# A change to a kernel

A Trainium2 kernel in raw Bass. Each change is traced through the code before it is run; then its result is given, and at the end why.

## The inputs

From the reference program:

~~~python
D_MODEL = 2048
BATCH = 1
SEQ = 512
DEPTH = 1
D_MIX = D_MODEL
WIDTH_A = D_MIX // 2
WIDTH_B = D_MIX - WIDTH_A
CHUNK = 128
HEADS_A = 8
DH_A = WIDTH_A // HEADS_A
HEADS_B = 16
DH_B = WIDTH_B // HEADS_B
Q_BLOCK = 128
EPS = 1e-6
SPLIT_SIZES = (WIDTH_A, WIDTH_A, WIDTH_A, WIDTH_B, WIDTH_B, WIDTH_B, WIDTH_B, HEADS_B)
D_IN = sum(SPLIT_SIZES)
DEPTH_2 = 2
GRID_W = 64
CTX_LEN = 256
GLA_HEADS = 4
GLA_DK = 256
GLA_DV = 256
GLA_KEY_W = GLA_HEADS * GLA_DK
GLA_VAL_W = GLA_HEADS * GLA_DV
GLA_GATE_RANK = 16
GLA_TAU = 16.0
GLA_CHUNK = 64
CONV_W = D_MODEL // 2
CONV_K = 3
POOL_W = D_MODEL
POOL_WINDOWS = (2, 4, 8, 16)
POOL_GROUP = POOL_W // len(POOL_WINDOWS)
E_SIZES = (GLA_KEY_W, GLA_VAL_W, GLA_GATE_RANK, GLA_GATE_RANK, GLA_KEY_W, GLA_VAL_W,
           CONV_W, CONV_W, CONV_W, CONV_W)
E_IN = sum(E_SIZES)
E_STATE_COLS = GLA_KEY_W + GLA_VAL_W + 2 * GLA_GATE_RANK
E_MIX = GLA_VAL_W + CONV_W
O_IN = 2 * POOL_W
LN_EPS = 1e-5
_drawn_inputs = setup_inputs
def setup_inputs(seed=0):
    out = dict(first_inputs(seed))
    for name, value in second_inputs(seed + 1).items():
        if name != "x":
            out[name + "_2"] = value
    return out
def setup_inputs(seed=0):
    import zlib
    import numpy as np
    out = dict(_drawn_inputs(seed))
    spreads = {}
    factors = {'b_ada': 4.917,
     'ln_v_b': 8.0,
     'ctx_2': 8.0,
     'c_ctx_2': 8.0,
     'b_ada_2': 6.424,
     'w_gate_f_2': 8.0,
     'b_gate_f_2': 8.0,
     'w_gate_b_2': 8.0,
     'b_gate_b_2': 8.0,
     'gla_norm_w_2': 47.913,
     'pool_scale_2': 46.305}
    for name, (base, spread) in spreads.items():
        noise = np.random.default_rng([zlib.crc32(name.encode()), seed]).standard_normal(out[name].shape)
        drawn = base * np.exp(spread * noise) if base else spread * noise
        out[name] = jnp.asarray(drawn.astype(out[name].dtype))
    for name, factor in factors.items():
        out[name] = (out[name] * factor).astype(out[name].dtype)
    return out
~~~

## The kernel

This version passes the check below. Parts that the changes do not touch are left out, as marked.

~~~python
import numpy as np
import concourse.bass as bass
from concourse import mybir
P = 128
D = 2048
S = 512
SC = 256
KT = D // P
GC = 512
NT = S // P
NTC = SC // P
EPS, LN_EPS = 1e-6, 1e-5
ALPHA = float(np.float32(4.0 ** 0.25))
# ... lines 14 to 16 left out
GRID_R, GRID_W = 8, 64
# ... lines 18 to 22 left out
def plan():
    g = []
    def add(name, w, col, n, mode, operand, kt=KT, tile0=0, tok=S, width=GC):
# ... lines 26 to 53 left out
    first = {}
    kc = 0
    for n, x in enumerate(g):
        x["kc"] = kc
        kc += x["kt"] if x["name"] != "va" else 0
        first.setdefault(x["name"], n)
# ... lines 60 to 66 stand in the diff
    return g, first, total
GROUPS, FIRST, CHUNKS = plan()
DVE_EVAC = ("wo1", "wo2", "wo3", "xp", "pool")
N_START = 8
VEC = {}
# ... lines 72 to 74 left out
    VEC[_n] = _at
# ... lines 76 to 82 left out
assert KT in [T_HEAD + sum(T_LEVEL[:n + 1]) for n in range(len(LEVELS))]
def first_use(operand):
    return next(n for n, x in enumerate(GROUPS) if x["operand"] == operand)
# ... lines 86 to 88 left out
def split_behind(n, t):
    g = GROUPS[n]
    if g["name"] == "gb" and g["i"] == 1 and t < 12:
        return [(1, t)]
    if g["name"] == "egb" and g["i"] == 1 and (t < 4 or t >= 8):
        return [(4, t)]
    if g["name"] == "gt" and g["i"] == 3:
        return [(6, t)]
    if g["name"] == "pool" and g["i"]:
        return [(7, 4 * (g["i"] - 1) + t)]
    return []
# ... lines 100 to 103 left out
def early(n):
    if n and GROUPS[n - 1]["operand"] == GROUPS[n]["operand"] or GROUPS[n]["name"] in ("cr", "pool"):
        return 0
    if GROUPS[n]["operand"] in LAST_TILES:
        return LAST_STEPS
    return min(GROUPS[n]["kt"], KT - 4)
# ... lines 110 to 114 left out
TMP = 0
AT_X_TOK, AT_START, AT_WS_RAW = 0, 8192, 16384
AT_RSTD_X, AT_PARK = 6144, 6656
# ... lines 118 to 124 stand in the diff
    2048, 2560, 3072, 7168, 8192, 9216, 10240, 11264, 13312, 15360, 15872)
AT_CONV, CONV_SLOTS = 3072, 7
AT_ROWS, AT_GATE = 2048, 4352
AT_OUT = 8704
ARENA = 17408
class Build:
    def __init__(self, nc, A, out):
        self.nc, self.A, self.out = nc, A, out
        f32, f32r, u8 = mybir.dt.float32, mybir.dt.float32r, mybir.dt.uint8
        def sb(name, shape, dt=f32):
            return nc.alloc_sbuf_tensor(name, shape, dt)
        self.op_hi = sb("op_hi", [P, KT, S], f32r)
        self.op_lo = sb("op_lo", [P, KT, S], f32r)
        self.Y = sb("Y", [P, KT, S])
# ... lines 139 to 141 left out
        self.a_raw = sb("a_raw", [P, 2, 2, GC])
        self.acc = sb("acc", [P, 2, 2, GC])
        self.const = sb("const", [P, N_CONST])
        self.masks = sb("masks", [P, len(LEVELS), P], u8)
        self.vec = sb("vec", [P, NVEC])
# ... lines 147 to 152 stand in the diff
        self.ident, self.ones = c[:, 0:P], c[:, P:2 * P]
        self.tri_gt, self.tri_lt = c[:, 2 * P:3 * P], c[:, 3 * P:4 * P]
        self.causal, self.eye2 = c[:, 4 * P:5 * P], c[:, 5 * P:6 * P]
# ... lines 156 to 162 left out
        self.bank_free = [self.sem("even_banks_free"), self.sem("odd_banks_free")]
# ... lines 164 to 167 left out
    def at(self, word, *shape):
        n = 1
        for k in shape:
            n *= k
        assert word + n <= ARENA, (word, shape)
        v = self.arena[:, word:word + n]
        if len(shape) == 2:
            v = v.rearrange("p (a b) -> p a b", a=shape[0])
        if len(shape) == 3:
            v = v.rearrange("p (a b c) -> p a b c", a=shape[0], b=shape[1])
        return v
    def sem(self, name):
        if name not in self.sems:
            self.sems[name] = self.nc.alloc_semaphore(name)
        return self.sems[name]
# ... lines 183 to 201 left out
def sync_program(B, sp):
    A, sem, at = B.A, B.sem, B.at
# ... lines 204 to 231 left out
        sp.wait_ge(sem("scaled"), 4 * m)
        sp.dma_start(B.x_sp, B.Y[:, :, :]).then_inc(sem("spilled"), 16)
    def weights(n, m, r=0):
# ... lines 235 to 240 left out
        first = k_tile(g, 2 * m) - g["tile0"]
# ... lines 242 to 258 left out
        before = n and GROUPS[n - 1]["part"] is not None
# ... lines 260 to 285 left out
        sp.dma_start(at(AT_XRES, 4, S), B.x_sp[:, 4 * i:4 * i + 4, :]).then_inc(sem("residual_in"), 16)
# ... lines 287 to 316 left out
    def head_turn(i):
        g = GROUPS[FIRST["beside"]]
        for m in range(KT):
# ... lines 320 to 322 left out
            cols = slice(col, col + GC) if isinstance(i, int) else bass.ds(i * 2 * GC + col, GC)
# ... lines 324 to 355 left out
    for n, name in enumerate(names):
# ... lines 357 to 376 left out
        if name == "f":
            sp.wait_ge(sem("op_tile"), KT)
            sp.wait_ge(sem("va_used"), 4 * SLABS)
            for r, v in enumerate(("ln_v_g", "ln_v_b")):
                sp.dma_start(at(TMP, 2, 1024)[:, r, :], A[v].to_broadcast([P, 1024])).then_inc(sem("ln_rows_in"), 16)
# ... lines 382 to 388 left out
        if name in ("wo1", "wo2", "wo3"):
            residual(n)
        if name == "wo1" and g["i"] == 3:
            sp.dma_start(at(AT_CTOK, NTC, D), A["ctx_2"][0].rearrange("(n p) d -> p n d", p=P)).then_inc(sem("ctx_in"), 16)
# ... lines 393 to 403 stand in the diff
        sp.dma_start(dst[32:33, d, :], B.A[b][0:1, cols]).then_inc(signal, 16)
N_ROW_LOADS = 12
LAG = 3
def pool_program(B, pool):
    nc, sem, at = B.nc, B.sem, B.at
# ... lines 409 to 417 left out
    pool.wait_ge(B.bank_free[n % 2], n // 2 + 1)
# ... lines 419 to 430 left out
    A, sem = B.A, B.sem
# ... lines 432 to 458 left out
def scalar_program(B, act):
    nc, sem, at, ps, Y = B.nc, B.sem, B.at, B.ps, B.Y
    ACT = mybir.ActivationFunctionType
    f32 = mybir.dt.float32
    Act = nc.scalar.activation
    def high_tile(c, width):
# ... lines 465 to 467 left out
        if c >= RING:
            act.wait_ge(sem("w_used"), c - RING + 1)
        Act(B.w_hi[:, c % RING, 0:width], B.w_raw[:, raw, c % 2, 0:width], ACT.Copy).then_inc(sem("hi_done"), 1)
    def step(n, t):
        c, k, width = GROUPS[n]["kc"], GROUPS[n]["kt"], GROUPS[n]["width"]
        after = GROUPS[n + 1]["width"] if n + 1 < len(GROUPS) else 0
        if t < k - 4:
            high_tile(c + 4 + t, width)
        elif after:
            high_tile(c + 4 + t, after)
# ... lines 478 to 484 stand in the diff
                    if t % 2 == 0:
                        act.wait_ge(B.w_in[raw], r * 16 + 16 * (t // (2 * RAW) + 1))
                    act.wait_ge(sem("w_used"), r * 8 + (t - RING + 1))
                    Act(B.w_hi[:, t % RING, 0:width], B.w_raw[:, raw, t % 2, 0:width],
                        ACT.Copy).then_inc(sem("hi_done"), 1)
        else:
# ... lines 491 to 496 stand in the diff
            if g["name"] == "gb" and t in (0, 8):
                act.wait_ge(sem("tmp_free"), tmp_uses(n) + t // 8)
            if g["name"] == "egb" and t == 0:
                act.wait_ge(sem("tmp_free"), tmp_uses(n) + 1)
            if g["name"] == "egb" and k >= 8:
# ... lines 502 to 504 left out
            if g["name"] == "pool" and t == 0:
                act.wait_ge(B.bank_free[(n - 1) % 2], (n - 1) // 2 + 1)
            high_operand(k)
    def high_operand(k):
        Act(B.op_hi[:, k, :], Y[:, k, :], ACT.Copy).then_inc(sem("op_high"), 1)
# ... lines 510 to 517 left out
            high_tile(GROUPS[n]["kc"] + 4 + t, GC)
# ... lines 519 to 524 left out
    def split_hi(operand, src, tok=S, tiles=KT, ready=None):
        if operand:
            last = max(x["kc"] + x["kt"] for x in GROUPS if x["operand"] == operand - 1)
            act.wait_ge(sem("w_used"), last)
        for t in range(tiles):
            Act(B.op_hi[:, t, 0:tok], src(t), ACT.Copy).then_inc(sem("op_high"), 1)
            if 4 <= t < 4 + early(first_use(operand)):
# ... lines 532 to 548 stand in the diff
                act.wait_ge(sem("x_turned"), 4 * j + 4)
            k = 4 * m + j
            if j >= 2:
                act.wait_ge(sem("squares_summed"), k - 1)
            Act(sqr[:, j % 2, :], Y[:, 4 * j:4 * j + 4, :].rearrange("p a b -> p (a b)"),
                ACT.Square).then_inc(sem("squared"), 1)
        act.wait_ge(sem("variance"), m + 1)
        r = at(AT_RSTD if m else AT_RSTD_X, 1, S)[:, 0, :]
# ... lines 557 to 574 stand in the diff
    Act(B.vec[:, :], ps[:, 0, 0:NVEC], ACT.Copy)
    nc.scalar.drain()
    Act(B.vec[:, 0:48], B.vec[:, 0:48], ACT.Silu).then_inc(sem("vec_ready"), 1)
# ... lines 578 to 584 stand in the diff
            act.wait_ge(sem("modulated"), k + 1)
            Act(B.op_hi[:, k, :], slab_input(B, slab)[:, t, :], ACT.Copy).then_inc(sem("op_high"), 1)
    for c in range(4):
        high_tile(c, GROUPS[FIRST["f"]]["width"])
    for n, g in enumerate(GROUPS):
# ... lines 590 to 606 left out
                act.wait_ge(sem("parked"), SLABS)
# ... lines 608 to 613 left out
        bank = 4 * (n % 2)
        free = B.bank_free[n % 2]
        if name not in DVE_EVAC:
            act.wait_ge(sem("w_used"), g["kc"] + g["kt"])
# ... lines 618 to 655 left out
        if name == "ck":
            Act(at(AT_KC, NTC, 1024)[:, :, i * GC:(i + 1) * GC], ps[:, bank:bank + 2, :], ACT.Copy).then_inc(free, 1)
        if name == "cv":
            Act(at(AT_VC, NTC, 1024)[:, :, i * GC:(i + 1) * GC], ps[:, bank:bank + 2, :], ACT.Copy).then_inc(free, 1)
# ... lines 660 to 662 left out
        if name == "r":
            act.wait_ge(sem("gates_cleared"), 2)
            Act(B.arena[0:32, AT_RT:AT_RT + S], ps[0:32, bank, :], ACT.Copy).then_inc(free, 1)
        if name == "ek":
            Act(Y[:, 4 * i:4 * i + 4, :], banks, ACT.Copy).then_inc(free, 1)
        if name == "eq":
            Act(Y[:, 8 + 4 * i:12 + 4 * i, :], banks, ACT.Copy, scale=DK ** -0.5).then_inc(free, 1)
        if name == "ev":
            Act(at(AT_VE, NT, 1024)[:, :, i * GC:(i + 1) * GC], banks, ACT.Copy).then_inc(free, 1)
        if name == "gt":
            Act(at(AT_GATE, KT, S)[:, 4 * i:4 * i + 4, :], banks, ACT.Silu).then_inc(free, 1)
# ... lines 674 to 696 stand in the diff
    nc, sem, at, ps, Y = B.nc, B.sem, B.at, B.ps, B.Y
    ACT = mybir.ActivationFunctionType
    Act = nc.scalar.activation
    logit, p_t = at(AT_LOGIT, 2, S), at(AT_PT, 2, S)
    kc = GROUPS[attention_first(k)]["kc"]
# ... lines 702 to 712 left out
                act.wait_ge(sem("w_used"), i * 16 + (c - RING + 1))
# ... lines 714 to 734 left out
        act.wait_ge(sem("w_used"), i * 16 + (kc + KT))
# ... lines 736 to 748 left out
    nc, sem, at, ps = B.nc, B.sem, B.at, B.ps
    ACT = mybir.ActivationFunctionType
    Act = nc.scalar.activation
# ... lines 752 to 755 left out
    Act(tc, tc, ACT.Exp, scale=-1.0)
    nc.scalar.drain()
    Act(tc, tc, ACT.Ln, bias=1.0).then_inc(sem("ctx_log"), 1)
# ... lines 759 to 765 left out
def gla_scalar(B, act):
    nc, sem, at, ps, Y = B.nc, B.sem, B.at, B.ps, B.Y
    ACT = mybir.ActivationFunctionType
    Act = nc.scalar.activation
# ... lines 770 to 772 left out
    first = FIRST["beside"]
    kc = GROUPS[first]["kc"]
# ... lines 775 to 786 left out
                act.wait_ge(sem("w_used"), i * 32 + (c - RING + 1))
# ... lines 788 to 790 left out
            act.wait_ge(sem("w_used"), i * 32 + (kc + KT * (k + 1)))
# ... lines 792 to 804 left out
        Act(tmp, tmp, ACT.Exp, scale=-1.0)
        high_to(6)
        nc.scalar.drain()
        Act(tmp, tmp, ACT.Ln, bias=1.0).then_inc(sem("g_log"), 1)
# ... lines 809 to 841 left out
        Act(at(AT_R, 1, S), at(AT_R, 1, S), ACT.Exp, scale=-0.5).then_inc(sem("o_deviation"), 1)
# ... lines 843 to 845 left out
def tensor_program(B, pe):
    nc, sem, at, ps, Y = B.nc, B.sem, B.at, B.ps, B.Y
    f32 = mybir.dt.float32
    mm = nc.tensor.matmul
    def turn(out, src, rows=P):
        return nc.tensor.transpose(out, src, B.ident[0:rows, 0:rows])
# ... lines 852 to 857 left out
    def tile_products(g, n, slot, t, taken=None, left=None):
        bank = 4 * (n % 2)
        k = k_tile(g, t)
        first, last_t = t == 0, t == g["kt"] - 1
        hi, lo = B.w_hi[:, slot, :], B.w_lo[:, slot, :]
        if g["mode"] == "T":
            w, tok = g["width"], g["tok"]
            for j in range((w + P - 1) // P):
# ... lines 866 to 871 stand in the diff
                cols = slice(j * P, j * P + m)
                mm(dst, hi[:, cols], B.op_hi[:, k, 0:tok], start=first, stop=False)
                mm(dst, hi[:, cols], B.op_lo[:, k, 0:tok], start=False, stop=False)
                last = mm(dst, lo[:, cols], B.op_hi[:, k, 0:tok], start=False, stop=last_t)
# ... lines 876 to 885 left out
    def group(n, r=None):
        g = GROUPS[n]
        c = lambda v, per: v if r is None else r * per + v
        if n >= 2:
            pe.wait_ge(B.bank_free[n % 2], c(n // 2, 1))
        pending = n >= 2 and GROUPS[n - 2]["part"] is not None
        taken = c(ordinal(n - 1), 2) if pending else None
        hook = n >= 1 and GROUPS[n - 1]["part"] is not None
        for t in range(g["kt"]):
# ... lines 895 to 915 stand in the diff
            pe.wait_ge(sem("squared"), 4 * m + j + 1)
            for t in range(4):
                last = mm(ps[:, 7, :], B.ones, sqr[:, j % 2, t, :], start=j + t == 0, stop=j + t == 6)
            last.then_inc(sem("squares_summed"), 1)
# ... lines 920 to 924 left out
        last = turn(ps[:, 0, r * P:r * P + k], rows[0:k, r, :], k)
# ... lines 926 to 936 left out
        last = turn(ps[:, 5 + h // 4, h % 4 * P:(h % 4 + 1) * P], at(AT_WS_RAW, HEADS_A, P)[:, h, :])
# ... lines 938 to 942 left out
            pe.wait_ge(sem("parked"), slab)
        else:
            pe.wait_ge(sem("variance"), 1)
# ... lines 946 to 1005 left out
    run(F["ev"], 1)
    gla_tensor(B, pe, tile_products)
# ... lines 1008 to 1015 stand in the diff
    run(F["gt"] + 2, 1)
# ... lines 1017 to 1032 stand in the diff
    mm = nc.tensor.matmul
    for n in (FIRST["v"], FIRST["v"] + 1):
        pe.wait_ge(B.bank_free[n % 2], n // 2 + 1)
    o = ordinal(FIRST["v"] + 2)
# ... lines 1037 to 1052 left out
def attention_tensor(B, pe, k, tile_products):
    nc, sem, at, ps = B.nc, B.sem, B.at, B.ps
    mm = nc.tensor.matmul
# ... lines 1056 to 1058 left out
    with pe.Fori(0, 2) as i:
# ... lines 1060 to 1063 left out
            tile_products(g, 0, (g["kc"] + t) % RING, t, left=left if t == 0 else None).then_inc(sem("w_used"), 1)
# ... lines 1065 to 1070 left out
        for s in range(18):
            if s < 16:
                pair, half, b = s // 8, s // 4 % 2, s % 4
# ... lines 1074 to 1102 left out
def context_tensor(B, pe):
    nc, sem, at, ps = B.nc, B.sem, B.at, B.ps
    mm = nc.tensor.matmul
# ... lines 1106 to 1109 left out
    pe.wait_ge(sem("normed"), 4)
# ... lines 1111 to 1119 left out
    for d in range(2):
        for t in range(NTC):
            for c in range(2):
                bank = 4 * d + 2 * t + c
# ... lines 1124 to 1138 left out
def gla_tensor(B, pe, tile_products):
    nc, sem, at, ps = B.nc, B.sem, B.at, B.ps
    mm = nc.tensor.matmul
# ... lines 1142 to 1148 left out
    kc = GROUPS[FIRST["beside"]]["kc"]
    with pe.Fori(0, GLA_HEADS) as i:
# ... lines 1151 to 1159 left out
                tile_products(g, 0, (kc + used) % RING, t, left=left if t == 0 else None).then_inc(sem("w_used"), 1)
# ... lines 1161 to 1211 left out
        for a in range(2):
            cols = slice(a * P, (a + 1) * P)
# ... lines 1214 to 1226 left out
def vector_program(B, dve):
    nc, sem, at, ps, Y = B.nc, B.sem, B.at, B.ps, B.Y
    ALU, AX = mybir.AluOpType, mybir.AxisListType
    f32 = mybir.dt.float32
    V = nc.vector
# ... lines 1232 to 1234 left out
            dve.wait_ge(sem("w_used"), c - RING + 1)
        V.tensor_tensor(B.w_lo[:, c % RING, 0:width], B.w_raw[:, c // 2 % RAW, c % 2, 0:width],
                        B.w_hi[:, c % RING, 0:width].bitcast(f32), ALU.subtract).then_inc(sem("lo_done"), 1)
    def part_tile(n, t):
# ... lines 1239 to 1249 left out
        for v, first in enumerate(vectors):
            col = B.vec[:, first + t:first + t + 1]
            sums = B.acc[:, o % 2, v, :]
# ... lines 1253 to 1257 left out
    def step(n, t):
        g = GROUPS[n]
        after = GROUPS[n + 1]["width"] if n + 1 < len(GROUPS) else 0
        if t < g["kt"] - 4:
            low_tile(g["kc"] + 4 + t, g["width"])
        elif after:
            low_tile(g["kc"] + 4 + t, after)
        if g["part"] is not None and g["name"] != "f":
            part_tile(n, t)
        if g["name"] == "egb":
            for j in range(8):
                if CONV_AT[j] == (g["i"], t):
                    conv_tile(j)
    def begun(n):
        return POOL_STEPS if n and GROUPS[n - 1]["name"] == "xp" else early(n)
    def ahead(n):
        g = GROUPS[n]
        c, k, width, part = g["kc"], g["kt"], g["width"], g["part"]
# ... lines 1276 to 1282 stand in the diff
                    dve.wait_ge(sem("hi_done"), r * 8 + (x + 1))
                    dve.wait_ge(sem("w_used"), r * 8 + (x - RING + 1))
                    V.tensor_tensor(B.w_lo[:, x % RING, 0:width], B.w_raw[:, x // 2 % RAW, x % 2, 0:width],
                                    B.w_hi[:, x % RING, 0:width].bitcast(f32), ALU.subtract).then_inc(sem("lo_done"), 1)
        else:
# ... lines 1288 to 1293 stand in the diff
        dve.wait_ge(sem(f"conv_in_{j}"), 16)
        dve.wait_ge(sem("conv_gate"), j + 1)
        x = at(AT_CONV, CONV_SLOTS, 4, S)[:, j % CONV_SLOTS, :, :]
        u, v = (x[:, k, :].rearrange("p (r w) -> p r w", w=GRID_W) for k in (1, 2))
        tap = [B.vec[:, VEC["conv"] + 8 * k + j:VEC["conv"] + 8 * k + j + 1] for k in range(3)]
# ... lines 1299 to 1303 left out
        V.scalar_tensor_tensor(out=v[:, :, 1:], in0=u[:, :, :-1], scalar=tap[0], in1=v[:, :, 1:],
                               op0=ALU.mult, op1=ALU.add)
        V.drain()
        V.scalar_tensor_tensor(out=v[:, :, :-1], in0=u[:, :, 1:], scalar=tap[2], in1=v[:, :, :-1],
                               op0=ALU.mult, op1=ALU.add)
# ... lines 1309 to 1316 left out
    def put_part(part, sums, col):
        bias = B.vec[:, VEC["b_ada"] + 4 * part:VEC["b_ada"] + 4 * part + 4]
# ... lines 1319 to 1322 left out
    def split_lo(t, src, tok=S, signal=True):
        V.tensor_tensor(B.op_lo[:, t, 0:tok], src, B.op_hi[:, t, 0:tok].bitcast(f32), ALU.subtract)\
            .then_inc(sem("op_tile"), 1)
    def last_use(operand):
        return max(x["kc"] + x["kt"] for x in GROUPS if x["operand"] == operand)
    def modulate(operand, shift, scale, src, tok=S, ready=None):
        if operand:
            dve.wait_ge(sem("w_used"), last_use(operand - 1))
        buf = at(TMP, 4, S)
        base = modulated(operand)
        V.drain()
        n = first_use(operand)
        for t in range(KT + 2):
            if t < KT:
                if t >= 4:
                    dve.wait_ge(sem("op_tile"), KT * operand + t - 3)
                if ready:
                    ready(t)
                V.tensor_scalar(buf[:, t % 4, 0:tok], src(t), B.mod[:, scale + t:scale + t + 1],
                                B.mod[:, shift + t:shift + t + 1], ALU.mult, ALU.add).then_inc(sem("modulated"), 1)
            if t >= 2:
                u = t - 2
                dve.wait_ge(sem("op_high"), KT * operand + u + 1)
                dve.wait_ge(sem("modulated"), base + u + 1)
                split_lo(u, buf[:, u % 4, 0:tok], tok)
                if 4 <= u < 4 + early(n):
                    step(n, u - 4)
    def low_operand(operand, k):
        dve.wait_ge(sem("op_high"), split_count(operand, k))
# ... lines 1352 to 1355 left out
    def last_tiles(operand):
        n = first_use(operand)
        step(n, 0)
# ... lines 1359 to 1375 stand in the diff
    def norm_chunk(j):
# ... lines 1377 to 1382 stand in the diff
        sums = B.acc[:, slab % 2, :, :].rearrange("p v c -> p (v c)")
        col = B.vec[:, VEC["c"] + kt:VEC["c"] + kt + 1]
# ... lines 1385 to 1392 left out
    def slab_columns(slab):
        dve.wait_ge(sem("start_summed"), slab + 1)
        k = SLAB * slab
        bias = B.vec[:, VEC["b_ada"]:VEC["b_ada"] + 32].rearrange("p (v c) -> p v c", v=2)[:, :, k:k + SLAB]
        mod = B.mod[:, 0:32].rearrange("p (v c) -> p v c", v=2)[:, :, k:k + SLAB]
        V.tensor_tensor(mod, ps[:, 7, 0:2 * SLAB].rearrange("p (v c) -> p v c", v=2), bias, ALU.add)
        V.drain()
        V.scalar_tensor_tensor(out=B.mod[:, 16 + k:16 + k + SLAB], in0=B.mod[:, 16 + k:16 + k + SLAB], scalar=1.0,
                               in1=B.vec[:, VEC["norm_g"] + k:VEC["norm_g"] + k + SLAB], op0=ALU.add, op1=ALU.mult)
# ... lines 1402 to 1405 left out
            dve.wait_ge(sem("op_high"), SLAB * (slab - 1))
# ... lines 1407 to 1417 left out
        dve.wait_ge(sem("op_high"), k + 1)
# ... lines 1419 to 1427 left out
        V.drain().then_inc(sem("parked"), 1)
# ... lines 1429 to 1443 left out
                dve.wait_ge(sem("squares_summed"), 4)
                V.tensor_scalar(at(AT_RSTD_X, S), ps[:, 7, :], 1.0 / D, EPS, ALU.mult, ALU.add)\
                    .then_inc(sem("variance"), 1)
            if kt == 14:
                dve.wait_ge(sem("deviation"), 1)
# ... lines 1449 to 1465 left out
    def scaled(m):
        def ready(t):
            if t % 4 == 0:
                if m != 1 and t < 12:
                    norm_chunk(t // 4 + 1)
                dve.wait_ge(sem("scaled"), 4 * (m - 1) + t // 4 + 1)
        return ready
    y_tile = lambda t: Y[:, t, :]
    for c in range(4):
        low_tile(c, GROUPS[FIRST["f"]]["width"])
    for n, g in enumerate(GROUPS):
# ... lines 1477 to 1488 left out
        bank = 4 * (n % 2)
        free = B.bank_free[n % 2]
        banks = ps[:, bank:bank + 4, :]
        if name in DVE_EVAC:
            dve.wait_ge(sem("w_used"), g["kc"] + g["kt"])
# ... lines 1494 to 1546 left out
        if name in TMP_USERS:
# ... lines 1548 to 1552 left out
            V.tensor_tensor(Y[:, t:t + 4, :], Y[:, t:t + 4, :], at(TMP, 4, S), ALU.mult).then_inc(sem("tmp_free"), 1)
            if name in ("gb", "egb") and i == 1:
                V.drain().then_inc(sem("mixer_out"), 1)
# ... lines 1556 to 1593 stand in the diff
            context_vector(B, dve)
            modulate(3, 48, 64, y_tile, ready=scaled(1))
        if name == "xp":
# ... lines 1597 to 1599 left out
        if name == "pool":
            if i == 0:
                m = FIRST["gt"] + 3
                for k in (m - 1, m):
                    dve.wait_ge(B.bank_free[k % 2], k // 2 + 1)
# ... lines 1605 to 1613 left out
    nc, sem, at, ps, Y = B.nc, B.sem, B.at, B.ps, B.Y
    ALU, AX = mybir.AluOpType, mybir.AxisListType
    V = nc.vector
    logit, neg_f, f_col, o_tok = at(AT_LOGIT, 2, S), at(AT_NEGF, 2, S), at(AT_FQ, NT, HEADS_B), at(AT_OTOK, 2, NT, P)
    kc = GROUPS[attention_first(k)]["kc"]
# ... lines 1619 to 1629 left out
                dve.wait_ge(sem("w_used"), i * 16 + (c - RING + 1))
# ... lines 1631 to 1671 left out
    nc, sem, at, ps = B.nc, B.sem, B.at, B.ps
    ALU = mybir.AluOpType
    V = nc.vector
    dve.wait_ge(sem("ctx_log"), 1)
    tc, la, kc = at(AT_TC, 8, GC), at(AT_LAC, 8, GC), at(AT_KC, NTC, 1024)
    for b in range(0, 8, 4):
        V.scalar_tensor_tensor(out=la[:, b:b + 4, :], in0=ps[:, b:b + 4, :], scalar=0.0, in1=tc[:, b:b + 4, :],
                               op0=ALU.min, op1=ALU.subtract)
# ... lines 1680 to 1687 left out
def gla_vector(B, dve):
    nc, sem, at, ps, Y = B.nc, B.sem, B.at, B.ps, B.Y
    ALU = mybir.AluOpType
    V = nc.vector
# ... lines 1692 to 1698 left out
    kc = GROUPS[FIRST["beside"]]["kc"]
    dve.sem_inc(sem("heads_done"), 1)
    with dve.Fori(0, GLA_HEADS) as i:
# ... lines 1702 to 1707 left out
                dve.wait_ge(sem("w_used"), i * 32 + (c - RING + 1))
# ... lines 1709 to 1715 left out
        V.scalar_tensor_tensor(out=tmp, in0=ps[:, 4:8, :], scalar=0.0, in1=tmp, op0=ALU.min, op1=ALU.subtract)
# ... lines 1717 to 1731 left out
        sums = at(AT_G, 2, 2, S)
# ... lines 1733 to 1810 left out
def pool_vector(B, dve, i, banks, free, step):
    nc, sem, at, Y = B.nc, B.sem, B.at, B.Y
    ALU = mybir.AluOpType
    V = nc.vector
# ... lines 1815 to 1818 left out
    sums = at(AT_ROWS, 4, (GRID_R + 1) * GRID_W).rearrange("p a (r w) -> p a r w", w=GRID_W)
# ... lines 1820 to 1837 left out
        last = V.scalar_tensor_tensor(out=out[:, :, r, :], in0=out[:, :, r, :], scalar=1.0 / (b - a),
                                      in1=g[:, :, r, :], op0=ALU.mult, op1=ALU.subtract)
# ... lines 1840 to 1843 left out
    B = Build(nc, A, out)
# ... lines 1845 to 1861 left out
def constants():
# ... lines 1863 to 1870 left out
    for h in LEVELS:
        pair = (row // (2 * h) == col // (2 * h)) & (row // h != col // h)
# ... lines 1873 to 1891 left out
~~~

## The check

Each version is built for the chip and then run in the instruction-level simulator with its race detector on. The run must end, and the outputs must be finite and agree with the reference within bounds. A version can fail by a data race, a semaphore race, a deadlock, NaN or inf, wrong values, a read of memory that it has not written, or a refusal by the build. The simulator fills memory that was never written with NaN and refuses most reads of bytes that still belong to an earlier tile.

## Change 1, to the kernel above

~~~diff
--- before.py
+++ after.py
@@ -60,7 +60,7 @@
     total = kc
     part = 8
     for start, count in ((first["f"], 7), (first["gb"], 5), (first["ck"], 2), (first["r"], 6),
-                         (first["egb"] + 1, 8)):
+                         (first["egb"] + 1, 5), (first["xp"] + 1, 3)):
         for j in range(count):
             g[start + j]["part"] = part
             part += 1
@@ -118,7 +118,9 @@
 START_RING, SLABS, SLAB = 6, 4, 4
 AT_VA, AT_K, AT_V, AT_WST, AT_BS, AT_F, AT_FQ = 2048, 6144, 10240, 14336, 15360, 16384, 16896
 AT_NEGF, AT_LOGIT, AT_PT, AT_OTOK, AT_QST, AT_KST = 2048, 3072, 4096, 5120, 14336, 15360
-AT_XRES, AT_SQ, AT_RSTD, AT_SUM = 2048, 4096, 8192, 12544
+AT_XRES, AT_SQ, AT_RSTD, AT_SUM, AT_QSUM = 2048, 4096, 8192, 12544, 13568
+AT_MR, AT_SHIFT, AT_MEAN, AT_MSQ = 6144, 6656, 7168, 7680
+SHIFT_AT, SHIFTED_AT, SQUARED_AT, SCALED_AT = 3, 5, 9, 13
 AT_CTOK, AT_KC, AT_VC, AT_RC, AT_WGC = 8704, 8704, 10752, 12800, 13056
 AT_LAC, AT_TC, AT_STO = 0, 4096, 13056
 AT_RT, AT_WG, AT_VE, AT_ST, AT_VH, AT_G, AT_E, AT_M, AT_AM, AT_R, AT_QB = (
@@ -147,6 +149,7 @@
         self.mod = sb("mod", [P, 144 + 32])
         self.bf = sb("bf", [P, 1])
         self.small = sb("small", [P, 96])
+        self.eps = sb("eps", [P, 1])
         self.arena = sb("arena", [P, ARENA])
         self.ps = nc.alloc_psum_tensor("ps", [P, 8, GC], f32)
         c = self.const
@@ -393,11 +396,12 @@
         if name == "cr":
             sp.wait_ge(sem("gates_cleared"), 1)
             gate_weights(B, sp, at(AT_WGC, 2, 1024), slice(0, 1024), sem("ctx_gates_in"))
-    for t in range(NT):
-        sp.wait_ge(sem("out_rows"), t + 1)
-        sp.dma_start(B.out[0, t * P:(t + 1) * P, :], at(AT_OUT, 2, D)[:, t % 2, :]).then_inc(sem(f"out_done_{t % 2}"), 16)
-    for k in range(2):
-        sp.wait_ge(sem(f"out_done_{k}"), 16 * NT // 2)
+    for j in range(4):
+        sp.wait_ge(sem("out_rows"), j + 1)
+        cols = slice(j * GC, (j + 1) * GC)
+        sp.dma_start(B.out[0].rearrange("(t p) d -> p t d", p=P)[:, :, cols], at(AT_OUT, NT, D)[:, :, cols])\
+            .then_inc(sem("out_done"), 16)
+    sp.wait_ge(sem("out_done"), 64)
 def gate_weights(B, sp, dst, cols, signal):
     for d, (w, b) in enumerate((("w_gate_f_2", "b_gate_f_2"), ("w_gate_b_2", "b_gate_b_2"))):
         sp.dma_start(dst[16 * d:16 * d + 16, d, :], B.A[w][0][:, cols]).then_inc(signal, 16)
@@ -478,7 +482,8 @@
     def ahead(n):
         c, k, width = GROUPS[n]["kc"], GROUPS[n]["kt"], GROUPS[n]["width"]
         after = GROUPS[n + 1]["width"] if n + 1 < len(GROUPS) else 0
-        if k == KT and after == width and not early(n) and not split_behind(n, 0):
+        if k == KT and after == width and not early(n) and not split_behind(n, 0) \
+                and GROUPS[n]["name"] not in ("wo2", "wo3"):
             with act.Fori(0, 2) as r:
                 for t in range(c + 4, c + 12):
                     raw = t // 2 % RAW
@@ -491,6 +496,7 @@
             for t in range(early(n), k):
                 step(n, t)
                 split_beside(n, t)
+                group_squares(n, t)
     def split_beside(n, t):
         g = GROUPS[n]
         for operand, k in split_behind(n, t):
@@ -532,17 +538,13 @@
                 step(first_use(operand), t - 4)
     def from_mod(operand, tok=S, m=None):
         def src(t):
-            if m is not None and t % 4 == 0 and t < 12:
-                gains(m, t // 4 + 1)
             act.wait_ge(sem("modulated"), modulated(operand) + t + 1)
             return at(TMP, 4, S)[:, t % 4, 0:tok]
         split_hi(operand, src, tok)
-    def norm(m, chunks=4):
+    def norm(m):
         sqr = at(AT_SQ, 2, 2048)
         for j in range(4):
-            if m >= 2:
-                act.wait_ge(sem("centred"), 4 * (m - 2) + j + 1)
-            elif m == 1:
+            if m == 1:
                 n = FIRST["wo1"] + j
                 act.wait_ge(B.bank_free[n % 2], n // 2 + 1)
             if m == 0:
@@ -557,18 +559,56 @@
         Act(r, r, ACT.Ln)
         nc.scalar.drain()
         Act(r, r, ACT.Exp, scale=-0.5).then_inc(sem("deviation"), 1)
-        for j in range(chunks):
-            gains(m, j)
-    def gains(m, j):
-        gain = VEC["norm_g"] if m == 0 else VEC["final_g"] if m == 1 else VEC["ln_g"] + 16 * (m - 2)
-        act.wait_ge(sem("normed"), 4 * (m - 1) + j + 1)
-        for t in range(4 * j, 4 * j + 4):
-            scale = B.vec[:, gain + t:gain + t + 1]
-            if m < 2:
-                last = Act(Y[:, t, :], Y[:, t, :], ACT.Copy, scale=scale)
-            else:
-                b = VEC["ln_b"] + 16 * (m - 2) + t
-                last = Act(Y[:, t, :], Y[:, t, :], ACT.Identity, scale=scale, bias=B.vec[:, b:b + 1])
+        if m:
+            for j in range(4):
+                act.wait_ge(sem("normed"), j + 1)
+                for t in range(4 * j, 4 * j + 4):
+                    scale = B.vec[:, VEC["final_g"] + t:VEC["final_g"] + t + 1]
+                    last = Act(Y[:, t, :], Y[:, t, :], ACT.Copy, scale=scale)
+                last.then_inc(sem("scaled"), 1)
+    def group_squares(n, t):
+        g = GROUPS[n]
+        if g["name"] not in ("wo2", "wo3") or t != (SHIFTED_AT + 2 if g["i"] == 1 else SHIFTED_AT) or not g["i"]:
+            return
+        k, j = ("wo2", "wo3").index(g["name"]), g["i"] - 1
+        act.wait_ge(sem("centred"), 7 * k + j + 1)
+        if j:
+            act.wait_ge(sem("squares_added"), 3 * k + j)
+        Act(at(AT_SQ, 2048), Y[:, 4 * j:4 * j + 4, :].rearrange("p a b -> p (a b)"),
+            ACT.Square).then_inc(sem("tile_squared"), 1)
+    def last_squares(k):
+        act.wait_ge(sem("squares_added"), 3 * k + 3)
+        for t in range(4):
+            act.wait_ge(sem("centred"), 7 * k + 4 + t)
+            Act(at(AT_SQ, 4, S)[:, t, :], Y[:, 12 + t, :], ACT.Square).then_inc(sem("tile_squared"), 1)
+    def deviation(k):
+        act.wait_ge(sem("variance"), k + 3)
+        r = at(AT_RSTD, S)
+        Act(r, r, ACT.Ln, bias=B.eps[:, 0:1])
+        nc.scalar.drain()
+        Act(r, r, ACT.Exp, scale=-0.5).then_inc(sem("deviation"), 1)
+    def stream_gain(k, t):
+        g, b = (VEC[v] + 16 * k + t for v in ("ln_g", "ln_b"))
+        return Act(Y[:, t, :], Y[:, t, :], ACT.Identity, scale=B.vec[:, g:g + 1], bias=B.vec[:, b:b + 1])
+    def normed_operand():
+        n = first_use(5)
+        act.wait_ge(sem("w_used"), GROUPS[n]["kc"])
+        for t in range(KT):
+            act.wait_ge(sem("tile_normed"), t + 1)
+            if t >= 4:
+                act.wait_ge(sem("op_tile"), KT * 5 + t - 3)
+            x = at(TMP, 4, S)[:, t % 4, :]
+            Act(x, Y[:, t, :], ACT.Identity, scale=B.mod[:, 112 + t:113 + t], bias=B.mod[:, 96 + t:97 + t])
+            nc.scalar.drain()
+            Act(B.op_hi[:, t, :], x, ACT.Copy).then_inc(sem("op_high"), 1)
+            if t >= 4:
+                if t - 4 < early(n):
+                    step(n, t - 4)
+                last = stream_gain(0, t - 4)
+                if t % 4 == 3:
+                    last.then_inc(sem("scaled"), 1)
+        for t in range(12, KT):
+            last = stream_gain(0, t)
         last.then_inc(sem("scaled"), 1)
     row_loads(B, act)
     act.wait_ge(sem("columns"), 1)
@@ -578,7 +618,7 @@
     for t in range(KT):
         act.wait_ge(sem("turned"), t + 1)
         Act(Y[:, t, :], ps[:, 1 + t % 4, :], ACT.Copy).then_inc(sem("x_turned"), 1)
-    norm(0, 0)
+    norm(0)
     for slab in range(SLABS):
         for t in range(SLAB):
             k = SLAB * slab + t
@@ -674,23 +714,32 @@
         if name == "egb" and i == 1:
             act.wait_ge(sem("mixer_out"), 2)
             last_tiles(4)
+        if name in ("wo2", "wo3") and i == 3:
+            last_squares(name == "wo3")
+            deviation(name == "wo3")
         if name == "wo2" and i == 3:
-            norm(2, 1)
-            from_mod(5, m=2)
+            normed_operand()
         if name == "pool" and i == 3:
             act.wait_ge(free, n // 2 + 1)
             last_tiles(7)
-    norm(3)
-    for t in range(NT):
-        for j in range(4):
-            k = 4 * t + j
+    def out_taken(j):
+        for t in range(NT):
+            k = 4 * j + t
             act.wait_ge(sem("out_turned"), k + 1)
-            if t >= 2 and j == 0:
-                act.wait_ge(sem(f"out_done_{t % 2}"), 16 * (t // 2))
-            Act(at(AT_OUT, 2, D)[:, t % 2, j * GC:(j + 1) * GC], ps[:, k % 4, :], ACT.Copy).then_inc(sem("out_taken"), 1)
+            Act(at(AT_OUT, NT, D)[:, t, j * GC:(j + 1) * GC], ps[:, OUT_BANK + k % 4, :], ACT.Copy)\
+                .then_inc(sem("out_taken"), 1)
         nc.scalar.drain().then_inc(sem("out_rows"), 1)
+    for j in range(4):
+        for t in range(4 * j, 4 * j + 4):
+            act.wait_ge(sem("tile_normed"), KT + t + 1)
+            last = stream_gain(1, t)
+        last.then_inc(sem("scaled"), 1)
+        if j:
+            out_taken(j - 1)
+    out_taken(3)
+OUT_BANK = 4 * ((len(GROUPS) - 1) % 2)
 CONV_AT = [(0, 9), (0, 12), (0, 15), (1, 1), (1, 4), (1, 7), (1, 10), (1, 13)]
-MOD_OPERANDS = {0: 0, 2: 16, 3: 32, 5: 48}
+MOD_OPERANDS = {0: 0, 2: 16, 3: 32}
 def modulated(operand):
     return MOD_OPERANDS[operand]
 def attention_scalar(B, act, k):
@@ -866,6 +915,8 @@
                 m = min(P, w - j * P)
                 if left:
                     left(j)
+                if j == 2 and t == 0 and g["name"] in ("wo2", "wo3") and g["i"] == 2:
+                    pe.wait_ge(sem("shift_taken"), ("wo2", "wo3").index(g["name"]) + 1)
                 if j == 3 and taken is not None:
                     pe.wait_ge(sem("part_taken"), taken)
                 dst = ps[0:m, bank + j, 0:tok]
@@ -895,21 +946,31 @@
             pe.wait_ge(sem("lo_done"), c(g["kc"] + t + 1, 32))
             pe.wait_ge(sem("op_tile"), KT * g["operand"] + g["tile0"] + t + 1)
             tile_products(g, n, (g["kc"] + t) % RING, t, taken if t == 0 else None).then_inc(sem("w_used"), 1)
+            if g["name"] in ("wo2", "wo3") and g["i"] == 1 and t == SHIFT_AT:
+                pe.wait_ge(sem("shift_added"), ("wo2", "wo3").index(g["name"]) + 1)
+                mm(ps[:, 4 * ((n + 1) % 2) + 2, :], B.ones, at(AT_SUM, S), start=True, stop=True)\
+                    .then_inc(sem("shift_summed"), 1)
             if hook and t == 5:
                 o = ordinal(n)
                 pe.wait_ge(sem("part_tile"), c(KT * o, 2 * KT))
                 pe.wait_ge(B.bank_free[(n - 1) % 2], c((n - 1) // 2 + 1, 1))
                 reduce_parts((o - 1) % 2, ps[:, 4 * ((n + 1) % 2) + 3, :],
                              2 if ctx_part(GROUPS[n - 1]["part"]) else 1).then_inc(sem("part_summed"), 1)
-    def norm_sums(m):
-        if m >= 2:
-            name = ("wo2", "wo3")[m - 2]
-            for n in (FIRST[name] + 2, FIRST[name] + 3):
-                pe.wait_ge(B.bank_free[n % 2], n // 2 + 1)
-            pe.wait_ge(sem("tiles_added"), m - 1)
-            for t in range(2):
-                last = mm(ps[:, 3, :], B.ones, at(AT_SUM, 2, S)[:, t, :], start=t == 0, stop=t == 1)
-            last.then_inc(sem("summed"), 1)
+    def last_sums(k):
+        n = FIRST[("wo2", "wo3")[k]] + 3
+        bank = 4 * ((n + 1) % 2)
+        pe.wait_ge(B.bank_free[(n - 1) % 2], (n - 1) // 2 + 1)
+        pe.wait_ge(sem("squares_added"), 3 * k + 3)
+        mm(ps[:, bank, :], B.ones, at(AT_SUM, S), start=True, stop=False)
+        mm(ps[:, bank + 1, :], B.ones, at(AT_QSUM, S), start=True, stop=False)
+        for t in range(4):
+            pe.wait_ge(sem("centred"), 7 * k + 4 + t)
+            last = mm(ps[:, bank, :], B.ones, Y[:, 12 + t, :], start=False, stop=t == 3)
+            if t == 3:
+                last.then_inc(sem("summed"), 1)
+            pe.wait_ge(sem("tile_squared"), 7 * k + 4 + t)
+            last = mm(ps[:, bank + 1, :], B.ones, at(AT_SQ, 4, S)[:, t, :], start=False, stop=t == 3)
+        last.then_inc(sem("squares_summed"), 1)
     def norm_squares(m):
         sqr = at(AT_SQ, 2, 4, S)
         for j in range(4):
@@ -1008,8 +1069,7 @@
     run(F["egb"], 1)
     run(F["wo2"], 1)
     run(F["wo2"] + 2, 1)
-    norm_sums(2)
-    norm_squares(2)
+    last_sums(0)
     run(F["xp"], 1)
     run(F["xp"] + 2, 1)
     run(F["gt"], 1)
@@ -1017,16 +1077,15 @@
     for i in range(4):
         group(F["pool"] + i)
     run(F["wo3"], 2)
-    norm_sums(3)
-    norm_squares(3)
-    for t in range(NT):
-        for j in range(4):
-            k = 4 * t + j
-            pe.wait_ge(sem("scaled"), 4 * 2 + j + 1)
+    last_sums(1)
+    for j in range(4):
+        pe.wait_ge(sem("scaled"), 4 * 2 + j + 1)
+        for t in range(NT):
+            k = 4 * j + t
             if k >= 4:
                 pe.wait_ge(sem("out_taken"), k - 3)
             for q in range(4):
-                last = turn(ps[:, k % 4, q * P:(q + 1) * P], Y[:, 4 * j + q, t * P:(t + 1) * P])
+                last = turn(ps[:, OUT_BANK + k % 4, q * P:(q + 1) * P], Y[:, 4 * j + q, t * P:(t + 1) * P])
             last.then_inc(sem("out_turned"), 1)
 def mixer_tensor(B, pe, reduce_parts):
     nc, sem, at, ps, Y = B.nc, B.sem, B.at, B.ps, B.Y
@@ -1276,7 +1335,7 @@
         after = GROUPS[n + 1]["width"] if n + 1 < len(GROUPS) else 0
         before = GROUPS[n - 1]["part"] if n else None
         if k == KT and after == width and not begun(n) and part is None and before is None and g["name"] != "egb" \
-                and not split_behind(n, 0):
+                and not split_behind(n, 0) and g["name"] != "wo3":
             with dve.Fori(0, 2) as r:
                 for t in range(8):
                     x = c + 4 + t
@@ -1288,6 +1347,7 @@
             for t in range(begun(n), k):
                 step(n, t)
                 split_beside(n, t)
+                statistics_beside(n, t)
                 if before is not None and t == max(7, begun(n)):
                     take_part(before, ps[:, 4 * ((n + 1) % 2) + 3, :], ordinal(n))
     def conv_tile(j):
@@ -1359,17 +1419,95 @@
         for j, k in enumerate(LAST_TILES[operand]):
             step(n, 1 + j)
             low_operand(operand, k)
+    def residual_scaled(k, i):
+        x = at(AT_XRES, 4, S)
+        dve.wait_ge(sem("residual_in"), 16 * (4 * k + i + 1))
+        if not i:
+            V.tensor_scalar(x, x, ALPHA, None, ALU.mult)
+        else:
+            V.scalar_tensor_tensor(out=x, in0=x, scalar=ALPHA, in1=at(AT_SHIFT, 1, S).to_broadcast([P, 4, S]),
+                                   op0=ALU.mult, op1=ALU.add)
+        V.drain()
+    def add_tiles(sums, x, first=False):
+        s = at(sums, 2, S)
+        if first:
+            V.tensor_tensor(s, x[:, 0:2, :], x[:, 2:4, :], ALU.add)
+        else:
+            V.tensor_tensor(s, s, x[:, 0:2, :], ALU.add)
+            V.drain()
+            V.tensor_tensor(s, s, x[:, 2:4, :], ALU.add)
+        V.drain()
+    def add_pair(sums):
+        s = at(sums, 2, S)
+        V.tensor_tensor(s[:, 0, :], s[:, 0, :], s[:, 1, :], ALU.add)
+    def statistics_beside(n, t):
+        g = GROUPS[n]
+        if g["name"] not in ("wo2", "wo3"):
+            return
+        k, i = ("wo2", "wo3").index(g["name"]), g["i"]
+        if i == 1 and t == SHIFTED_AT:
+            shift, y = at(AT_SHIFT, 1, S), Y[:, 0:4, :]
+            dve.wait_ge(sem("shift_summed"), k + 1)
+            V.tensor_scalar(shift[:, 0, :], ps[:, 4 * ((n + 1) % 2) + 2, :], -1.0 / GC, None, ALU.mult)
+            V.drain().then_inc(sem("shift_taken"), 1)
+            V.tensor_tensor(y, y, shift.to_broadcast([P, 4, S]), ALU.add)
+            V.drain().then_inc(sem("centred"), 1)
+            add_tiles(AT_SUM, y, True)
+        if i and t == SQUARED_AT:
+            dve.wait_ge(sem("tile_squared"), 7 * k + i)
+            add_tiles(AT_QSUM, at(AT_SQ, 4, S), i == 1)
+            if i == 3:
+                add_pair(AT_SUM)
+                add_pair(AT_QSUM)
+            V.drain().then_inc(sem("squares_added"), 1)
+            if i == 3 and not k:
+                b, gain = (B.vec[:, VEC[v]:VEC[v] + 16] for v in ("ln_b", "ln_g"))
+                shift, scale = B.mod[:, 96:112], B.mod[:, 112:128]
+                V.tensor_tensor(B.small[:, 72:88], b, scale, ALU.mult)
+                V.drain()
+                V.tensor_tensor(shift, shift, B.small[:, 72:88], ALU.add)
+                V.tensor_tensor(scale, scale, gain, ALU.mult)
+                V.drain()
+        if t == SCALED_AT:
+            residual_scaled(k + 1, i)
+    def statistics(k):
+        n = FIRST[("wo2", "wo3")[k]] + 3
+        bank = 4 * ((n + 1) % 2)
+        mean, msq, r = (at(w, S) for w in (AT_MEAN, AT_MSQ, AT_RSTD))
+        dve.wait_ge(sem("summed"), k + 1)
+        V.tensor_scalar(mean, ps[:, bank, :], 1.0 / D, None, ALU.mult)
+        V.drain()
+        V.tensor_tensor(msq, mean, mean, ALU.mult)
+        V.drain()
+        dve.wait_ge(sem("squares_summed"), 8 + k + 1)
+        V.scalar_tensor_tensor(out=r, in0=ps[:, bank + 1, :], scalar=1.0 / D, in1=msq,
+                               op0=ALU.mult, op1=ALU.subtract).then_inc(sem("variance"), 1)
+        dve.wait_ge(sem("deviation"), k + 3)
+        V.tensor_tensor(at(AT_MR, S), mean, r, ALU.mult)
+        V.drain()
+    def norm_tiles(first, count):
+        y = Y[:, first:first + count, :]
+        V.tensor_tensor(y, y, at(AT_RSTD, 1, S).to_broadcast([P, count, S]), ALU.mult)
+        V.drain()
+        V.tensor_tensor(y, y, at(AT_MR, 1, S).to_broadcast([P, count, S]), ALU.subtract)
+        V.drain().then_inc(sem("tile_normed"), count)
+    def normed_operand():
+        n = first_use(5)
+        norm_tiles(0, 1)
+        norm_tiles(1, 1)
+        for p in range(KT // 2):
+            for t in (2 * p, 2 * p + 1):
+                dve.wait_ge(sem("op_high"), KT * 5 + t + 1)
+                split_lo(t, at(TMP, 4, S)[:, t % 4, :])
+                if t % 2 == 0 and p + 1 < KT // 2:
+                    norm_tiles(t + 2, 2)
+            for t in (2 * p - 4, 2 * p - 3):
+                if 0 <= t < early(n):
+                    step(n, t)
     def norm(m, chunks=4):
-        eps = EPS if m < 2 else LN_EPS
-        if m >= 2:
-            dve.wait_ge(sem("summed"), m - 1)
-            for j in range(4):
-                y = Y[:, 4 * j:4 * j + 4, :]
-                V.scalar_tensor_tensor(out=y, in0=ps[:, 3:4, :].to_broadcast([P, 4, S]), scalar=-1.0 / D, in1=y,
-                                       op0=ALU.mult, op1=ALU.add).then_inc(sem("centred"), 1)
         dve.wait_ge(sem("squares_summed"), 4 * m + 4)
         r = at(AT_RSTD if m else AT_RSTD_X, 1, S)
-        V.tensor_scalar(r[:, 0, :], ps[:, 7, :], 1.0 / D, eps, ALU.mult, ALU.add).then_inc(sem("variance"), 1)
+        V.tensor_scalar(r[:, 0, :], ps[:, 7, :], 1.0 / D, EPS, ALU.mult, ALU.add).then_inc(sem("variance"), 1)
         dve.wait_ge(sem("deviation"), m + 1)
         for j in range(chunks):
             norm_chunk(j)
@@ -1377,6 +1515,7 @@
         y = Y[:, 4 * j:4 * j + 4, :]
         V.tensor_tensor(y, y, at(AT_RSTD, 1, S).to_broadcast([P, 4, S]), ALU.mult).then_inc(sem("normed"), 1)
     V.memset(B.small[:, :], 0.0)
+    V.memset(B.eps[:, :], LN_EPS)
     ring = at(AT_START, START_RING, 1024)
     def accumulate(n):
         slab, kt = divmod(n, KT)
@@ -1556,38 +1695,44 @@
                 last_tiles(GROUPS[n + 1]["operand"])
         if name in ("wo1", "wo2", "wo3"):
             k = ("wo1", "wo2", "wo3").index(name)
-            dve.wait_ge(sem("residual_in"), 16 * (4 * k + i + 1))
             gate = 48 * k + 32
             x = at(AT_XRES, 4, S)
-            if k:
-                V.tensor_scalar(x, x, ALPHA, None, ALU.mult)
-                V.drain()
+            if not k:
+                dve.wait_ge(sem("residual_in"), 16 * (i + 1))
             for t in range(4):
                 f = 4 * i + t
                 last = V.scalar_tensor_tensor(out=Y[:, f, :], in0=ps[:, bank + t, :],
                                               scalar=B.mod[:, gate + f:gate + f + 1], in1=x[:, t, :],
                                               op0=ALU.mult, op1=ALU.add)
-            last.then_inc(free, 1)
-            if k:
+                if k and i == 3:
+                    last.then_inc(sem("centred"), 1)
+            if k and i == 3:
+                V.drain().then_inc(free, 1)
+            else:
+                last.then_inc(free, 1)
+            if k and i == 0:
                 V.drain()
-                pair = at(AT_SUM, 2, S)
-                if i == 0:
-                    V.tensor_tensor(pair, Y[:, 0:2, :], Y[:, 2:4, :], ALU.add)
-                else:
-                    for f in (4 * i, 4 * i + 2):
-                        V.tensor_tensor(pair, pair, Y[:, f:f + 2, :], ALU.add)
-                        V.drain()
-                if i == 3:
-                    V.drain().then_inc(sem("tiles_added"), 1)
+                s = at(AT_SUM, 2, S)
+                V.tensor_tensor(s, Y[:, 0:2, :], Y[:, 2:4, :], ALU.add)
+                V.drain()
+                add_pair(AT_SUM)
+                V.drain().then_inc(sem("shift_added"), 1)
+            if k and i in (1, 2):
+                V.drain().then_inc(sem("centred"), 1)
+                add_tiles(AT_SUM, Y[:, 4 * i:4 * i + 4, :])
             if name == "wo1" and i == 3:
                 def turned(t):
                     dve.wait_ge(sem("ctx_turned"), t + 1)
                 modulate(2, 144, 160, lambda t: ps[:, t % 4, 0:SC], SC, ready=turned)
+            if k and i == 3:
+                statistics(k - 1)
             if name == "wo2" and i == 3:
-                norm(2, 1)
-                modulate(5, 96, 112, y_tile, ready=scaled(2))
+                normed_operand()
             if name == "wo3" and i == 3:
-                norm(3)
+                norm_tiles(0, 1)
+                norm_tiles(1, 1)
+                for t in range(2, KT, 2):
+                    norm_tiles(t, 2)
         if name == "cr":
             norm(1)
         if name == "cv" and i == 1:
~~~

### Trace

1. Hunks in order.
- `plan`: parts go to egb1, wo2 0-3 (5) and xp1-3 (3), where xp0 had one before.
- Arena: adds AT_QSUM 13568, AT_MR 6144, AT_SHIFT 6656, AT_MEAN 7168, AT_MSQ 7680, and the step constants.
- New `B.eps` tile.
- sync: four column-block output DMAs on `out_done`.
- ACT: wo2/wo3 leave the `Fori`. New `group_squares`, `last_squares`, `deviation`, `normed_operand`, and a new output loop on OUT_BANK.
- PE: `shift_taken` wait, a shift matmul into bank +2, `last_sums`, and transposes reordered.
- DVE: new `statistics_beside`, `statistics`, `norm_tiles`, `normed_operand` and evacuation code. wo3 leaves its `Fori`.

2. Arena. XRES is 2048-4096, SQ 4096-6144, MR 6144, SHIFT 6656, MEAN 7168, MSQ 7680-8192, RSTD 8192-8704, SUM 12544-13568, QSUM 13568-14592: disjoint. OUT is 8704+8192=16896, under 17408. OUT overlaps SUM and QSUM, but ACT writes OUT only after `tile_normed`, which DVE raises after waiting on `summed` and `squares_summed`.

3. Parts. The counts 7+5+2+6+5+3=28 give parts 8 to 35. Part 31 (mod up to column 128) belongs to wo2 i=2, so it is taken at wo2 i=3, `t == max(7, begun(n))`=7. The fold of gain and bias runs at t=9, after the drains of `add_tiles`. The fold b*scale+shift, then scale*gain, is algebraically right. `B.small` has other users that are not printed.

4. Semaphore counts.
- `centred` per k: 1 at i=1 t=5, 1 at evacuation i=1, 1 at i=2, 4 at i=3, total 7. Waits are 7k+j+1 and 7k+4+t, which match.
- `tile_squared`: 3+4=7, which matches.
- `squares_added`: 3 per k.
- `variance` and `deviation`: two earlier, then k+3.
- `squares_summed`: 8, then 9 and 10.
- `scaled`: 4, then 8 (t=7, 11, 15 and the end), then 12. PE waits 9..12. All agree.

5. Could the DVE wait on `residual_in` at t=13 hang? `step(n,11)` precedes it, so lo_done has reached tile c+15 and every weight tile of group n can be loaded. The body of `residual` is partly left out. Nothing printed closes a cycle.

6. `normed_operand`. ACT t=0 waits `tile_normed` 1. DVE raises 1, 1, then 2 each from p=0 on. ACT t=4 waits op_tile 81 and tile_normed 5; DVE gives tiles 4,5 at p=1 after op_high 83. DVE p=2 runs step 0, whose hi tile ACT made at t=4. At p=7 no further norm is due. TMP slot t%4 is rewritten after op_tile 80+t-3, so its reader is done. `then_inc(..., count)` uses 2; the Trainium skill states compute semaphores step by 1, though the printed builder takes a number and nothing shows a refusal.

7. PSUM in wo2. At i=1 (group n), PE after t=3 waits `shift_added` 1, which DVE raises after draining the i=0 evacuation, so bank `4*((n+1)%2)+2` is free. DVE reads it, raises `shift_taken`, and PE in i=2 waits before j=2, t=0. The part hook uses bank +3. `last_sums` writes banks +0 and +1 of the other parity after `bank_free` of wo2 i=2. xp0 rewrites them only after op_tile 81, past `statistics`. This closes for wo2.

8. Does the same hold for wo3? ACT and DVE were taken out of their `Fori` for wo3. On PE the call stays `run(F["wo3"], 2)`, while wo2 is `run(F["wo2"], 1)` and `run(F["wo2"] + 2, 1)`. The body of `run` is left out, but `def group(n, r=None)` with `c = lambda v, per: v if r is None else r * per + v` scales weights by 32, parts by 2*KT and bank_free by 1 per r. That looks like a two-group body repeated at run time, and wo3's four groups before `last_sums` are covered by count 2. Groups whose shapes differ (pool) are issued one by one with `group`.

9. The new PE code is chosen by static `g["i"]`. With the body built from wo3 i=0 and i=1, the two trips are:
- r=0: i=0, then i=1. After t=3, `wait shift_added >= 2`, the matmul into the i=0 bank +2, and shift_summed 2. Correct.
- r=1 stands for groups 2 and 3. The i==2 wait on `shift_taken` was never emitted. In group 3 after t=3 the same instructions run again: `shift_added` is already 2, so the wait passes at once. `mm(ps[:, 4 * ((n + 1) % 2) + 2, :], B.ones, at(AT_SUM, S), ...)` writes the bank holding group 2's third output tile.

10. What orders that write with DVE's evacuation of group 2? Group 3 waits bank_free of group 1 at its start. Its t=0..3 need lo_done for tiles made by DVE in group 2's `ahead`, steps 12 to 15, before that evacuation. wo3 has no part, so no hook waits on group 2's bank_free. The first tile made after the evacuation is t=4, too late. So the extra matmul is unordered with DVE's read of bank +2. It is also unordered with `add_tiles(AT_SUM, ...)`, which rewrites AT_SUM at the i=2 evacuation while PE reads it. PE's three or four k tiles take longer than four DVE instructions, so values may survive, but no semaphore makes it so.

11. Missing `shift_taken` wait at r=1: group 2's t=0 needs a lo tile from DVE step 12 of group 1, after the shift read at t=5, so this one is ordered anyway.

12. Output. k=4j+t; PE waits out_taken k-3. ACT takes block j-1 after scaling block j, so neither blocks the other. `out_done` is waited only at the full 64. Fine.

13. Weighing. The wo2 path, counts, layout and output close. The remaining fault is wo3's PE loop: if `run(..., 2)` repeats one body, as the `r` arithmetic indicates, the shift matmul fires again in group 3, against DVE's reads of that PSUM bank and its writes of AT_SUM. Forecast: a data race reported there. The doubt is the unseen body of `run`; if it unrolls, the version should pass.

Verdict before the run: it fails with a data race (chance of passing: 40 in 100).

### Result

The version passed the check. It also gave the right result on a Trainium2 chip.

## Why change 1 passed

A near version deadlocked:

~~~text
DeadlockException: Deadlock detected!
simulate(): machine quiescent with 7 timeline(s) still parked — deadlock:
  Core 0: DVE waits for ACT, ACT waits for PE, PE waits for DVE.
  The program has branches, so an instruction said to be still to come may never run.
  Core 0: DVE is stuck at I-10421 (TensorTensor, kernel.py:1434): tile_squared (Sem217) is 0 and must be >= 1. ACT I-4881 (Activation, kernel.py:583) would add 1, but comes 50 instructions after I-4770, where ACT is stuck; 10 more instructions would add to it.
[cut]
~~~

From that version to this one:

~~~diff
--- before.py
+++ after.py
@@ -484,5 +484,5 @@
         after = GROUPS[n + 1]["width"] if n + 1 < len(GROUPS) else 0
         if k == KT and after == width and not early(n) and not split_behind(n, 0) \
-                and GROUPS[n]["name"] != "wo3":
+                and GROUPS[n]["name"] not in ("wo2", "wo3"):
             with act.Fori(0, 2) as r:
                 for t in range(c + 4, c + 12):
~~~

One place that breaks easily is the supply of `tile_squared` during wo2. In ACT's `ahead(n)` only the `else` branch calls `group_squares(n, t)`; the `act.Fori(0, 2)` branch only makes hi weight tiles. wo2 with i = 1, 2, 3 meets the other loop conditions: its operand repeats, so `early(n)` is 0, and `split_behind` names no wo2. `GROUPS[n]["name"] not in ("wo2", "wo3")` is what sends these groups to the `else` branch.

The near version excluded only wo3. DVE at wo2 i = 1, t = 9 then executes `dve.wait_ge(sem("tile_squared"), 7 * k + i)`, a wait for 1, which is the reported wait with value 0. The reported ACT increment, at line 583, is the first in `last_squares`, by the line numbers of the diff's hunks; it comes after wo2's weight loops. The message counts it plus 10 more, 11 in all: 4 for wo2 and 7 for wo3. The intended total is 14, so wo2's three `group_squares` are missing.

Likely ACT waits on `w_used`, PE on `lo_done`, and DVE makes no further lo tile until its square arrives. The deciding rule comes from the code: a group whose increments another engine awaits must take a branch that makes them. The message confirms the cycle. The passing version and its chip run show that this failure is absent.

The trace in hindsight. Step 4 called `tile_squared` "3+4=7, which matches" without asking which branch of ACT's `ahead` emits the three. Step 1 only listed "ACT: wo2/wo3 leave the `Fori`". The printed condition and the lone `group_squares(n, t)` in the `else` branch show the dependence.

Steps 8, 9, 10 and 13 turned `run(F["wo3"], 2)` into a repeated body and rested the forecast on it. The printed `r` arithmetic allows such a body but does not establish that wo3 uses one. The printed guard `g["name"] in ("wo2", "wo3") and g["i"] == 2` pointed the other way: it would have no effect for wo3 if only i = 0 and 1 were emitted. That is a hint, not proof. The pass reports no race, so the data race that step 13 forecast was wrong; whether wo3 is unrolled there remains unsettled by the printed lines.

Step 10's claim that PE's tiles outlast DVE's evacuation was an unsupported timing estimate, and orders nothing.

To carry over. When work that increments a semaphore is added to only one branch of a weight-streaming routine, evaluate the branch condition for every group whose increments another engine awaits. A count of intended increments is not enough.
